# A change to a kernel

A Trainium2 kernel in Tile for eight cores. Each change is traced through the code before it is run; then its result is given, and at the end why.

## The inputs

From the reference program:

~~~python
D_MODEL = 1024
BATCH = 1
SEQ = 512
DEPTH = 1
CHUNK = 64
NORM_EPS = 1e-6
N_HEADS_A = 4
HEAD_DIM_A = 128
KEY_DIM_A = N_HEADS_A * HEAD_DIM_A
VAL_DIM_A = N_HEADS_A * HEAD_DIM_A
CONV_WIDTH = 4
CONV_DIM = 2 * KEY_DIM_A + VAL_DIM_A
N_Q_HEADS_B = 8
N_KV_HEADS_B = 2
GQA_GROUP = N_Q_HEADS_B // N_KV_HEADS_B
HEAD_DIM_B = 64
Q_DIM_B = N_Q_HEADS_B * HEAD_DIM_B
KV_DIM_B = N_KV_HEADS_B * HEAD_DIM_B
WINDOW = 128
WINDOW_CHUNKS = WINDOW // CHUNK
IN_PROJ_WIDTHS = (CONV_DIM, VAL_DIM_A, N_HEADS_A, N_HEADS_A, Q_DIM_B, KV_DIM_B, KV_DIM_B, D_MODEL, D_MODEL)
IN_PROJ_DIM = sum(IN_PROJ_WIDTHS)
N_EXPERT_GROUPS = 4
EXPERTS_PER_GROUP = 4
N_EXPERTS = N_EXPERT_GROUPS * EXPERTS_PER_GROUP
TOP_K_IN_GROUP = 2
D_FF_EXPERT = 256
kernel_name = "hybrid_deltanet_swa_hmoe_block"
_drawn_inputs = setup_float32
def setup_float32(seed: int = 0) -> dict:
    key = jax.random.key(0)
    ks = jax.random.split(key, 20)
    f32 = jnp.float32
    L = DEPTH
    def dense(k, shape, fan_in):
        return jax.random.normal(k, shape, f32) * fan_in ** -0.5
    def gain(k, shape):
        return 1.0 + 0.02 * jax.random.normal(k, shape, f32)
    dt = jnp.exp(jax.random.uniform(ks[5], (L, N_HEADS_A), f32, jnp.log(1e-3), jnp.log(1e-1)))
    return {
        "x": jax.random.normal(ks[0], (BATCH, SEQ, D_MODEL), f32),
        "norm_mix_w": gain(ks[1], (L, D_MODEL)),
        "w_in": dense(ks[2], (L, D_MODEL, IN_PROJ_DIM), D_MODEL),
        "conv_w": dense(ks[3], (L, CONV_WIDTH, CONV_DIM), CONV_WIDTH),
        "a_log": jnp.log(jax.random.uniform(ks[4], (L, N_HEADS_A), f32, 1.0, 16.0)),
        "dt_bias": dt + jnp.log(-jnp.expm1(-dt)),
        "delta_norm_w": gain(ks[6], (L, HEAD_DIM_A)),
        "sinks": 0.5 * jax.random.normal(ks[7], (L, N_Q_HEADS_B), f32),
        "w_out_a": dense(ks[8], (L, VAL_DIM_A, D_MODEL), VAL_DIM_A),
        "w_out_b": dense(ks[9], (L, Q_DIM_B, D_MODEL), Q_DIM_B),
        "w_out": dense(ks[10], (L, D_MODEL, D_MODEL), D_MODEL),
        "norm_ffn_w": gain(ks[11], (L, D_MODEL)),
        "w_router_group": dense(ks[12], (L, D_MODEL, N_EXPERT_GROUPS), D_MODEL),
        "b_router_group": 0.01 * jax.random.normal(ks[13], (L, N_EXPERT_GROUPS), f32),
        "w_router_expert": dense(ks[14], (L, D_MODEL, N_EXPERTS), D_MODEL),
        "b_router_expert": 0.01 * jax.random.normal(ks[15], (L, N_EXPERTS), f32),
        "w_gate": dense(ks[16], (L, N_EXPERTS, D_MODEL, D_FF_EXPERT), D_MODEL),
        "w_up": dense(ks[17], (L, N_EXPERTS, D_MODEL, D_FF_EXPERT), D_MODEL),
        "w_down": dense(ks[18], (L, N_EXPERTS, D_FF_EXPERT, D_MODEL), D_FF_EXPERT),
        "norm_final_w": gain(ks[19], (D_MODEL,)),
    }
def setup_float32(seed=0):
    import zlib
    import numpy as np
    out = dict(_drawn_inputs(seed))
    spreads = {}
    factors = {'norm_mix_w': 2.678,
     'delta_norm_w': 12.297,
     'sinks': 64.0,
     'b_router_group': 54.081,
     'b_router_expert': 38.696,
     'norm_final_w': 8.067,
     'norm_ffn_w': 8.0}
    for name, (base, spread) in spreads.items():
        noise = np.random.default_rng([zlib.crc32(name.encode()), seed]).standard_normal(out[name].shape)
        drawn = base * np.exp(spread * noise) if base else spread * noise
        out[name] = __import__('jax').numpy.asarray(drawn.astype(out[name].dtype))
    for name, factor in factors.items():
        out[name] = (out[name] * factor).astype(out[name].dtype)
    return out
def setup_inputs():
    return {k: jnp.asarray(v).astype(jnp.bfloat16) for k, v in setup_float32(0).items()}
~~~

## The kernel

This version passes the check below. Parts that the changes do not touch are left out, as marked.

~~~python
from concourse import mybir
import concourse.bass as bass
import numpy as np
import ml_dtypes
from concourse.libnrt import get_dma_mask_from_physical, logical_to_physical_core_id
f32 = mybir.dt.float32
f16 = mybir.dt.float16
bf = mybir.dt.bfloat16
A = mybir.AluOpType
AF = mybir.ActivationFunctionType
AX = mybir.AxisListType
NEG = -1e30
CAP = 32
def input_shard_spec():
    r8 = ("core_a", "core_b", "hbm")
    return {
        "a_log": (None, ("core_a", "core_b")),
        "dt_bias": (None, ("core_a", "core_b")),
        "sinks": (None, r8),
        "w_gate": (None, r8, None, None),
        "w_up": (None, r8, None, None),
        "w_down": (None, r8, None, None),
    }
def _consts():
# ... lines 25 to 28 left out
    tri = same & (i[:, None] <= i[None, :])
    ind = ch[:, None] == np.arange(2)[None, :]
    strict = same & (i[:, None] > i[None, :])
# ... lines 32 to 41 left out
    return np.concatenate([ident, tri, same, strict, b8.T, b8, strict & ~near, ind, i[:, None] >= CAP, np.tile(np.arange(64)[None, :] + 1, (128, 1)), dm, dm0], axis=1).astype(ml_dtypes.bfloat16)
def kernel(tc, ins, outs):
    nc = tc.nc
    V, S, G, T, Y = nc.vector, nc.scalar, nc.gpsimd, nc.tensor, nc.sync
# ... lines 46 to 54 left out
    with tc.sbuf_pool(name="sb", bufs=1) as pool, tc.sbuf_pool(name="tmp", bufs=3) as tmp:
# ... lines 56 to 59 left out
        SHARE = {"g16": "xs0", "PT": "xs2", "zg": "wv", "sg2": "xs1", "qx": "xs2", "AT": "xs2x", "X": "wk", "kd": "sg1", "sg0": "wv", "wu": "xs3", "st": "wnb", "NT": "M", "N": "MT", "N2": "M2", "N2T": "M2T",
                 "Yy": "F", "F2": "Q", "zs": "eU"}
        PERSIST = set("rG rB rO rX0 rX1 nfr rC rY0 rY1 rY2 rY3 rF0 rF1 cb cf wob woa wo nw wr br wgu wdn onesb eps id16 xo ob4 yb16 wrf brf".split())
        def sb(shape, dt, name=None):
            cnt[0] += 1
            if name is None:
                nb = int(np.prod(shape[1:])) * (4 if dt == f32 else 2)
                return tmp.tile(shape, dt, name=f"t{cnt[0]}", tag=f"tmp{nb}", bufs=4 if nb == 2048 else 3)
            if name in PERSIST:
                return pool.tile(shape, dt, name=name)
            return cur[0].tile(shape, dt, name=name, tag=SHARE.get(name, name))
        def behind(a, b):
            tc.add_manual_dep(a.ins, b.ins.name, mybir.DependencyInfo(mybir.DependencyClass.NoSync, mybir.DependencyReason.DATA), reason="issue order")
        def chain(*i):
            for a, b in zip(i, i[1:]):
                behind(b, a)
        def ps(dt=f32, tag="c"):
            cnt[0] += 1
            n = 512 if dt == f32 else 1024
            return pp[2].tile([128, n], dt, name=f"p{cnt[0]}", tag=f"bank_{tag}", bufs=pp[1][tag])
# ... lines 80 to 86 left out
        wz0 = pool.tile([128, 512], bf, name="wz0")
# ... lines 88 to 91 left out
        with tc.collective(replica_groups=[list(range(8))],
# ... lines 93 to 170 left out
            onesb = sb([128, 128], bf, "onesb")
# ... lines 172 to 178 left out
            id16 = sb([128, 128], f16, "id16")
            V.tensor_copy(out=id16[:], in_=idb)
            hx = [sb([128, 515], f16, f"hx{n}") for n in range(3)]
            for n in range(3):
# ... lines 183 to 187 left out
            P = sb([128, 4, 256], f16, "P")
# ... lines 189 to 194 left out
            for _ in range(7):
                T.matmul(pw[:], wz0[:, 0:128], wz0[:], start=True, stop=True)
            pw = ps()
            for k in range(8):
                T.matmul(pw[:, k:k + 1], wnr[0:1, k * 128:k * 128 + 128], onesb[0:1, 0:1], start=True, stop=True)
            wnc = sb([128, 8], f32, "wnc")
            V.tensor_scalar(out=wnc[:], in0=pw[:, 0:8], scalar1=1.0 / 16, scalar2=None, op0=A.mult)
            eps16 = sb([128, 1], f32, "eps16")
            V.memset(eps16[:], 1e-6 / 256)
            def square(t):
                junk = sb([128, 1024], f16)
                if t in (0, 2):
                    return S.activation(junk[:], xs[t][:], AF.Square, accum_out=ssq[:, t:t + 1])
                else:
                    return V.scalar_tensor_tensor(out=junk[:], in0=xs[t][:], scalar=1.0, in1=xs[t][:], op0=A.mult, op1=A.mult, accum_out=ssq[:, t:t + 1])
            def transp(h):
                pk = [ps(tag="cf"[h]) for _ in range(4)]
                for i in range(2):
                    t = 2 * h + i
                    for k in range(8):
                        T.matmul(pk[k // 2][:, (k % 2) * 256 + i * 128:(k % 2) * 256 + i * 128 + 128], xs[t][:, k * 128:k * 128 + 128], idb, start=True, stop=True)
                return pk
            def evac(h, pk):
                v_, s_ = [], []
                for j in range(4):
                    dst, src = hT[:, 2 * j:2 * j + 2, h * 256:h * 256 + 256], pk[j][:].rearrange("p (k c) -> p k c", k=2)
                    if j % 2 == 0:
                        v_.append(V.tensor_tensor(out=dst, in0=src, in1=wnc[:, 2 * j:2 * j + 2].unsqueeze(2).to_broadcast([128, 2, 256]), op=A.mult))
                    else:
                        for k in range(2):
                            s_.append(S.mul(dst[:, k, :], src[:, k, :], wnc[:, 2 * j + k:2 * j + k + 1]))
                return v_, s_
            sq_ = [square(t) for t in range(3)]
            junk = sb([128, 1024], f16)
            sq3 = V.scalar_tensor_tensor(out=junk[:, 0:512], in0=xs[3][:, 0:512], scalar=1.0, in1=xs[3][:, 0:512], op0=A.mult, op1=A.mult, accum_out=ssq[:, 3:4])
            sq4 = S.activation(junk[:, 512:1024], xs[3][:, 512:1024], AF.Square, accum_out=ssq[:, 4:5])
            sq5 = V.tensor_tensor(out=ssq[:, 3:4], in0=ssq[:, 3:4], in1=ssq[:, 4:5], op=A.add)
            r1 = S.activation(rsd[:], ssq[:, 0:4], AF.Ln, bias=eps16[:], scale=1.0 / (1024 * 256))
            r2 = S.activation(rsd[:], rsd[:], AF.Exp, scale=-0.5)
            pk0 = transp(0)
            ev0 = evac(0, pk0)
            D = sb([128, 4, 128], f16, "Dd")
# ... lines 237 to 239 left out
            prs = ps(tag="f")
            mrs = T.matmul(prs[:], onesb[:], D[:].rearrange("p i c -> p (i c)"), start=True, stop=True)
            crs = V.tensor_copy(out=rsB[:], in_=prs[:])
            chain(sq_[0], sq_[2], sq4, r1, r2, *ev0[1], *ev1[1])
            chain(sq_[1], sq3, sq5, *ev0[0], *ds, ev1[0][0], crs, ev1[0][1])
            pe = {"r": [mrs]}
            sinkf = sb([128, 1], f32, "sinkf")
            V.tensor_copy(out=sinkf[:], in_=sc[:, 2:3])
            dtf = sb([128, 1], f32, "dtf")
            V.tensor_copy(out=dtf[:], in_=sc[:, 1:2])
            nea = sb([128, 1], f32, "nea")
            S.activation(nea[:], sc[:, 0:1], AF.Exp)
            V.tensor_scalar(out=nea[:], in0=nea[:], scalar1=-1.0, scalar2=None, op0=A.mult)
            dnf = sb([128, 1], f32, "dnf")
            dg = sb([128, 12, 128], f16, "dg")
            for n in (1, 2, 0):
                for j in range(4):
                    (V if n == 1 and j % 2 == 0 else G).tensor_scalar(out=dg[:, n * 4 + j, :], in0=id16[:], scalar1=cw[:, n, j:j + 1], scalar2=None, op0=A.mult)
            slI = sb([128, 128], bf, "slI")
            G.tensor_scalar(out=slI[:], in0=idb, scalar1=pcs[:, 0:1], scalar2=None, op0=A.mult)
            f2 = "p t c -> p (t c)"
            def hk(k):
                return hT[:, k, :]
            def htok(t, k):
                return hT[:, k, t * 128:t * 128 + 128]
            def proj(w, tag):
                p = ps(tag=tag)
                for k in range(8):
                    T.matmul(p[:], w(k), hk(k), start=(k == 0), stop=(k == 7))
                return p
            def sigm(src, out):
                e = sb([128, 512], f32)
                S.activation(e[:], src, AF.Exp, scale=-1.0)
                S.activation(e[:], e[:], AF.Ln, bias=1.0)
                S.activation(out, e[:], AF.Exp, scale=-1.0)
            R = {}
            def conv(n, w, tag):
                p = proj(w, tag)
                V.tensor_tensor(out=hx[n][:, 3:515], in0=p[:], in1=rsB[:], op=A.mult)
                yield
                p2 = ps(tag=tag)
                for j in range(4):
                    T.matmul(p2[:], dg[:, n * 4 + j, :], hx[n][:, j:j + 512], start=(j == 0), stop=(j == 3))
                s = sb([128, 512], f32, f"sg{n}")
                sigm(p2[:], s[:])
                o = sb([128, 512], f16, f"cv{n}")
                V.tensor_tensor(out=o[:], in0=p2[:], in1=s[:], op=A.mult)
                R[n] = o
                yield
            def bcol(c):
                return c.unsqueeze(2).to_broadcast([128, 4, 128])
            def expo(l, tag):
                p = ps(tag=tag)
                for n in range(2):
                    T.matmul(p[:], l, R["DT"][n][:].rearrange(f2), start=(n == 0), stop=(n == 1))
                return p
            def hilo(x, nm):
                n = x.shape[1]
                o = sb([128, 2 * n], f16, nm)
                V.tensor_copy(out=o[:, 0:n], in_=x)
                V.tensor_tensor(out=o[:, n:2 * n], in0=x, in1=o[:, 0:n], op=A.subtract)
                return o
            def bc(m):
                return m.unsqueeze(1).to_broadcast([128, 4, 128])
            def mat(nm):
                return sb([128, 4, 128], f16, nm)
            def th_ab():
# ... lines 307 to 313 left out
                V.tensor_tensor(out=yab[:, 4:8], in0=pabv[:, 1, :], in1=rsd[:], op=A.mult)
                V.tensor_scalar(out=yab[:, 4:8], in0=yab[:, 4:8], scalar1=dtf[:, 0:1], scalar2=None, op0=A.add)
                vbs = sb([128, 4, 64], f16, "vbs")
                R["vb"] = vbs
                aab = sb([128, 8], f32, "aab")
                V.scalar_tensor_tensor(out=aab[:], in0=yab[:], scalar=-1.0, in1=yab[:], op0=A.mult, op1=A.min)
                S.activation(aab[:], aab[:], AF.Exp)
                S.activation(aab[:], aab[:], AF.Ln, bias=1.0)
                spl = sb([128, 8], f32, "spl")
                V.scalar_tensor_tensor(out=spl[:], in0=yab[:], scalar=0.0, in1=aab[:], op0=A.max, op1=A.add)
                gl = sb([128, 4], f32, "gl")
                V.tensor_scalar(out=gl[:], in0=spl[:, 4:8], scalar1=nea[:, 0:1], scalar2=None, op0=A.mult)
                gs = hilo(gl[:], "gs")
                DT = [mat("DG0"), mat("DG1")]
                for t in range(4):
                    for n in range(2):
                        V.tensor_scalar(out=DT[n][:, t, :], in0=tri, scalar1=gs[:, 4 * n + t:4 * n + t + 1], scalar2=None, op0=A.mult)
                R["DT"] = DT
                nsp = sb([128, 4], f32, "nsp")
                G.tensor_scalar(out=nsp[:], in0=spl[:, 0:4], scalar1=-1.0, scalar2=None, op0=A.mult)
                yield
                eL = sb([128, 512], f32, "eU")
                for n in range(2):
                    pL = ps()
                    for i in range(2):
                        for m in range(2):
                            pe.setdefault("L", []).append(T.matmul(pL[:, i * 128:i * 128 + 128], DT[m][:, 2 * n + i, :], strict, start=(m == 0), stop=(m == 1)))
                    for i in range(2):
                        t = 2 * n + i
# ... lines 343 to 374 left out
            def th_k(h):
                tk = slice(h * 256, h * 256 + 256)
                ts = (2 * h, 2 * h + 1)
                def half(nm):
                    if nm not in hm_:
                        hm_[nm] = mat(nm)
                    return hm_[nm]
                def bc2(m):
                    return m.unsqueeze(1).to_broadcast([128, 2, 128])
                def mm(*terms):
                    p = ps()
                    for i, t in enumerate(ts):
                        for n, (l, r) in enumerate(terms):
                            lt = id16[:] if l is None else l[:, t, :]
                            rt = id16[:] if r is None else r[:, t, :]
                            T.matmul(p[:, i * 128:i * 128 + 128], lt, rt, start=(n == 0), stop=(n == len(terms) - 1))
                    return p
                def ev(p, nm, eng, plus=None):
                    m = half(nm)
                    dst = m[:, 2 * h:2 * h + 2, :].rearrange(f2)
                    if plus is not None:
                        V.tensor_tensor(out=dst, in0=p[:, 0:256], in1=plus[:, 2 * h:2 * h + 2, :].rearrange(f2), op=A.add)
                    elif eng == "v":
                        V.tensor_copy(out=dst, in_=p[:, 0:256])
                    else:
                        S.copy(dst, p[:, 0:256])
                    return m
# ... lines 402 to 409 left out
                e = sb([128, 256], f32)
                S.activation(e[:], p2[:, 0:256], AF.Exp, scale=-1.0)
                S.activation(e[:], e[:], AF.Ln, bias=1.0)
                S.activation(e[:], e[:], AF.Exp, scale=-1.0)
                kr = sb([128, 256], f16)
                V.tensor_tensor(out=kr[:], in0=p2[:, 0:256], in1=e[:], op=A.mult)
# ... lines 416 to 418 left out
                p = ps()
                T.matmul(p[:, 0:256], onesb[:], sq[:], start=True, stop=True)
                r = sb([128, 256], f32)
                S.activation(r[:], p[:, 0:256], AF.Ln, bias=eps[:])
                rr = sb([128, 256], f16)
                S.activation(rr[:], r[:], AF.Exp, scale=-0.5)
                V.tensor_tensor(out=kT[:, tk], in0=kr[:], in1=rr[:], op=A.mult)
                yield
                pkk = ps()
                for i, t in enumerate(ts):
                    T.matmul(pkk[:, i * 128:i * 128 + 128], kT[:, t * 128:t * 128 + 128], kT[:, t * 128:t * 128 + 128], start=True, stop=True)
                L16 = half("L16")
                Lh = L16[:, 2 * h:2 * h + 2, :]
                V.scalar_tensor_tensor(out=Lh.rearrange(f2), in0=pkk[:, 0:256], scalar=-1.0, in1=R["eL"][:, tk], op0=A.mult, op1=A.mult)
                ptr = ps(f16)
                for i, t in enumerate(ts):
# ... lines 435 to 438 left out
                V.tensor_tensor(out=MT[:, hs_, :], in0=ptr[:, 0:256].rearrange("p (t c) -> p t c", t=2), in1=bc2(b8t), op=A.mult)
                G.tensor_tensor(out=IM[:, hs_, :], in0=M[:, hs_, :], in1=bc2(id16[:]), op=A.add)
                G.tensor_tensor(out=Lo[:, hs_, :], in0=Lh, in1=bc2(b8n), op=A.mult)
                yield
# ... lines 443 to 445 left out
                F = ev(mm((M2, M2T), (None, None)), "F", "s")
                Q = ev(mm((M2T, IM)), "Q", "v", IM)
# ... lines 448 to 451 left out
                NT = ev(mm((Lo, S8)), "NT", "s")
                N = ev(mm((S8, Lo)), "N", "v")
# ... lines 454 to 460 left out
                yield
                hm_["S64"] = R["S64"]
                ev(mm((Q8, F2)), "S64", "vs"[h])
                yield
            def th_v():
# ... lines 466 to 468 left out
                X = sb([128, 4, 256], f16, "X")
                kd = sb([128, 4, 2, 128], f16, "kd")
                ptk = ps(f16, "f")
                for t in range(4):
                    T.transpose(ptk[:, t * 128:t * 128 + 128], kT[:, t * 128:t * 128 + 128], id16[:])
                kn = mat("kn")
                S.copy(kn[:].rearrange(f2), ptk[:, 0:512])
                for e in range(2):
                    G.tensor_tensor(out=kd[:, :, e, :], in0=kn[:], in1=bcol(ex[:, 12 + 4 * e:16 + 4 * e]), op=A.mult)
                V.tensor_tensor(out=X[:, :, 0:128], in0=kn[:], in1=ex[:, 4:8].unsqueeze(2).to_broadcast([128, 4, 128]), op=A.mult)
                yield
                ptk2 = ps(f16, "f")
                for t in range(4):
                    T.transpose(ptk2[:, t * 128:t * 128 + 128], vT[:, t * 128:t * 128 + 128], id16[:])
                V.tensor_tensor(out=X[:, :, 128:256], in0=ptk2[:, 0:512].rearrange("p (t c) -> p t c", t=4),
                                in1=ex[:, 0:4].unsqueeze(2).to_broadcast([128, 4, 128]), op=A.mult)
                R["X"], R["kd"] = X, kd
                yield
            def th_q():
                yield from conv(0, lambda k: wq[:, k, :], "f")
                qT, kT = R[0], R[1]
                sqq = sb([128, 512], bf, "sqq")
                V.scalar_tensor_tensor(out=sqq[:], in0=qT[:], scalar=128 * 128 * 1e-6, in1=qT[:], op0=A.mult, op1=A.mult)
                R["sqq"] = sqq
                pR = expo(onesb[:], "f")
                eG = sb([128, 512], f16, "eG")
                S.activation(eG[:], pR[:], AF.Exp)
                pQ = expo(strict, "f")
                eQ = mat("eQ")
                S.activation(eQ[:].rearrange(f2), pQ[:], AF.Exp)
                eQm = mat("eQm")
                G.tensor_tensor(out=eQm[:], in0=eQ[:], in1=bc(tri), op=A.mult)
                yield
                pqk = ps(tag="f")
                for t in range(4):
                    T.matmul(pqk[:, t * 128:t * 128 + 128], kT[:, t * 128:t * 128 + 128], qT[:, t * 128:t * 128 + 128], start=True, stop=True)
                qk = mat("qk")
                V.tensor_tensor(out=qk[:].rearrange(f2), in0=pqk[:], in1=eQm[:].rearrange(f2), op=A.mult)
                R["qk"] = qk
                yield
                qd = sb([128, 512], f16, "qd")
                G.tensor_tensor(out=qd[:], in0=qT[:], in1=eG[:], op=A.mult)
                R["qd"] = qd
                yield
            def th_z():
                V.tensor_copy(out=dnf[:], in_=dnw[:])
                zs = sb([128, 512], f32, "zs")
                zt = R["fill"][0]
                sigm(zt[:], zs[:])
                zg = sb([128, 512], f32, "zg")
                V.scalar_tensor_tensor(out=zg[:], in0=zt[:], scalar=dnf[:, 0:1], in1=zs[:], op0=A.mult, op1=A.mult)
                R["zg"] = zg
                yield
            def th_b():
# ... lines 523 to 525 left out
                yield
                vb2 = sb([128, 4, 2, 64], f16, "vb2")
                for n in range(2):
                    G.tensor_scalar(out=vb2[:, :, n, :], in0=R["vb"][:], scalar1=pcs[:, 1 + n:2 + n], scalar2=None, op0=A.mult)
                yield
                mx = sb([128, 4], f32, "mx")
                pS_ = [ps(tag="f"), ps(tag="f")]
                for t in range(4):
                    o = pS_[t // 2][:, (t % 2) * 192:(t % 2) * 192 + 192]
                    T.matmul(o, qbT[:, t * 128:t * 128 + 128], kbp[:, t * 128:t * 128 + 192], start=True, stop=False)
                    T.matmul(o, slI[:], dm0b if t == 0 else dmb, start=False, stop=True)
                for n in range(2):
                    V.tensor_reduce(out=mx[:, 2 * n:2 * n + 2], in_=pS_[n][:, 0:384].rearrange("p (t c) -> p t c", t=2), axis=AX.X, op=A.max)
                yield
                nm = sb([128, 4], f32, "nm")
                V.tensor_scalar(out=nm[:], in0=mx[:], scalar1=sinkf[:, 0:1], scalar2=-1.0, op0=A.max, op1=A.mult)
                den = sb([128, 8], f32, "den")
                for t in range(4):
                    S.activation(P[:, t, 64:256], pS_[t // 2][:, (t % 2) * 192:(t % 2) * 192 + 192], AF.Exp, bias=nm[:, t:t + 1], accum_out=den[:, t:t + 1])
                S.activation(den[:, 4:8], nm[:], AF.Exp, bias=sinkf[:, 0:1])
                V.tensor_tensor(out=den[:, 0:4], in0=den[:, 0:4], in1=den[:, 4:8], op=A.add)
                V.reciprocal(out=den[:, 0:4], in_=den[:, 0:4])
                for t in range(4):
                    V.tensor_scalar(out=P[:, t, 64:256], in0=P[:, t, 64:256], scalar1=den[:, t:t + 1], scalar2=None, op0=A.mult)
                yield
                pPT = ps(f16, "f")
                for t in range(4):
                    for n in range(2):
                        if t == 0 and n == 0:
                            continue
                        T.transpose(pPT[:, (2 * t + n) * 128:(2 * t + n) * 128 + 128], P[:, t, n * 128:n * 128 + 128], id16[:])
                PT = sb([128, 8, 128], f16, "PT")
                S.copy(PT[:, 1:4, :].rearrange(f2), pPT[:, 128:512])
                V.tensor_copy(out=PT[:, 4:8, :].rearrange(f2), in_=pPT[:, 512:1024])
                yield
                pob = ps(tag="f")
                for t in range(4):
                    if t:
                        T.matmul(pob[:, t * 128:t * 128 + 128], vb2[:, t - 1, :, :].rearrange("p a b -> p (a b)"), PT[:, 2 * t, :], start=True, stop=False)
                    T.matmul(pob[:, t * 128:t * 128 + 128], vb2[:, t, :, :].rearrange("p a b -> p (a b)"), PT[:, 2 * t + 1, :], start=(t == 0), stop=True)
                ob = sb([128, 512], f16, "ob")
                V.tensor_copy(out=ob[:], in_=pob[:])
                inc = cc.remote_dma_broadcast_einops(rB[:], ob[:], remote_sem=cc.sems[1], rearrange="R p (S c) -> S p R c")
                cc.wait_inc(cc.sems[1], inc, acquire=[rB[:]])
                yield
            def th_g():
                g16 = sb([128, 8, 2, 64], f16, "g16")
                for j in range(2):
                    gt = R["fill"][1 + j]
                    e = sb([128, 512], f32)
                    S.activation(e[:], gt[:], AF.Exp, scale=-1.0)
                    S.activation(e[:], e[:], AF.Ln, bias=1.0)
                    S.activation(g16[:, :, j, :], e[:].rearrange("p (r c) -> p r c", r=8), AF.Exp, scale=-1.0)
                    yield
                inc = cc.remote_dma_broadcast_einops(rG[:], g16[:].rearrange("p s j c -> p (s j c)"), remote_sem=cc.sems[0], rearrange="R p (S c) -> S p R c")
                cc.wait_inc(cc.sems[0], inc, acquire=[rG[:]])
                yield
            def th_d():
                S64, X, kd, qk, qd = (R[n] for n in ("S64", "X", "kd", "qk", "qd"))
                cd = R["ab"][1]
                wu = sb([128, 4, 256], f16, "wu")
                for n in range(2):
                    p = ps()
                    for t in range(2):
                        T.matmul(p[:, t * 256:t * 256 + 256], S64[:, 2 * n + t, :], X[:, 2 * n + t, :], start=True, stop=True)
                    if n == 0:
                        V.tensor_copy(out=wu[:, 0:2, :].rearrange(f2), in_=p[:])
                    else:
                        S.copy(wu[:, 2:4, :].rearrange(f2), p[:])
                AT = sb([128, 4, 2, 128], f16, "AT")
                for n in range(2):
                    p = ps()
                    for t in range(2):
                        T.matmul(p[:, t * 256:t * 256 + 256], wu[:, 2 * n + t, 0:128], kd[:, 2 * n + t, :, :].rearrange("p e c -> p (e c)"), start=True, stop=True)
                    dst = AT[:, 2 * n:2 * n + 2, :, :].rearrange("p t e c -> p (t e c)")
                    if n == 0:
                        V.tensor_copy(out=dst, in_=p[:])
                    else:
                        S.copy(dst, p[:])
                st = sb([128, 8, 128], f16, "st")
                pse = [ps(), ps()]
                R["fill"] = []
                def fill():
                    for w in (lambda k: wz[:, k, :], lambda k: wg[:, k, 0:128], lambda k: wg[:, k, 128:256]):
                        p = ps(tag="f")
                        for k in range(8):
                            yield T.matmul(p[:], w(k), hk(k), start=(k == 0), stop=(k == 7))
                        raw = sb([128, 512], f16, f"raw{len(R['fill'])}")
                        S.copy(raw[:], p[:])
                        o = sb([128, 512], f16, f"fill{len(R['fill'])}")
                        G.tensor_tensor(out=o[:], in0=raw[:], in1=rsB[:], op=A.mult)
                        R["fill"].append(o)
                fl_ = fill()
                for c in range(7):
                    t, e = c // 2, c % 2
                    sl = pse[e][:, t * 128:t * 128 + 128]
                    m = T.matmul(sl, kd[:, t, e, :], wu[:, t, 128:256], start=True, stop=(c == 0))
                    if c == 0:
                        V.tensor_copy(out=st[:, 1, :], in_=sl)
                    else:
                        m = T.matmul(sl, AT[:, t, e, :], st[:, c, :], start=False, stop=True)
                        behind(m, last)
                        V.scalar_tensor_tensor(out=st[:, c + 1, :], in0=st[:, c, :], scalar=cd[:, c:c + 1], in1=sl, op0=A.mult, op1=A.add)
                    last = m
                    for _ in range(3):
                        f_ = next(fl_, None)
                        if f_ is not None:
                            behind(f_, last)
                            last = f_
                for _ in fl_:
                    pass
                pRT = ps()
                for t in range(4):
                    T.matmul(pRT[:, t * 128:t * 128 + 128], wu[:, t, 0:128], qk[:, t, :], start=True, stop=True)
                RT = sb([128, 512], f16, "RT")
                V.tensor_tensor(out=RT[:], in0=qd[:], in1=pRT[:], op=A.add)
                oa = sb([128, 512], f16, "oa")
                pO = [ps(), ps()]
                yield
                for n in range(2):
                    tk = slice(n * 256, n * 256 + 256)
                    for i in range(2):
                        t = 2 * n + i
                        T.matmul(pO[n][:, i * 128:i * 128 + 128], wu[:, t, 128:256], qk[:, t, :], start=True, stop=False)
                        for e in range(2):
                            c = 2 * t + e
                            if c:
                                T.matmul(pO[n][:, (c % 4) * 64:(c % 4) * 64 + 64], st[:, c, :], RT[:, c * 64:c * 64 + 64], start=False, stop=(e == 1))
                    so = sb([128, 256], bf)
                    S.activation(so[:], pO[n][:, 0:256], AF.Square)
                    pn = ps()
                    T.matmul(pn[:, 0:256], onesb[:], R["sqq"][:, tk], start=True, stop=False)
                    T.matmul(pn[:, 0:256], onesb[:], so[:], start=False, stop=True)
                    og = sb([128, 256], f32)
                    V.tensor_tensor(out=og[:], in0=pO[n][:, 0:256], in1=R["zg"][:, tk], op=A.mult)
                    rs = sb([128, 256], f32)
                    S.activation(rs[:], pn[:, 0:256], AF.Ln, bias=epq[:], scale=1.0 / 128)
                    S.activation(rs[:], rs[:], AF.Exp, scale=-0.5)
                    V.tensor_tensor(out=oa[:, tk], in0=og[:], in1=rs[:], op=A.mult)
                    yield
                inc = cc.remote_dma_broadcast_einops(rO[:], oa[:], remote_sem=cc.sems[2], rearrange="R p (S c) -> S p R c")
                cc.wait_inc(cc.sems[2], inc, acquire=[rO[:]])
                yield
            def th_y():
                rBv = rB[:].rearrange("p (h e) c -> p h e c", e=2)
                ob4 = sb([128, 4, 64], f16, "ob4")
                G.tensor_tensor(out=ob4[:], in0=rBv[:, :, 0, :], in1=rBv[:, :, 1, :], op=A.add)
                pyb = ps(tag="f")
                for d in range(8):
                    for h in range(4):
                        T.matmul(pyb[:, d * 64:d * 64 + 64], wob[:, h, d * 128:d * 128 + 128], ob4[:, h, :], start=(h == 0), stop=(h == 3))
                yb = sb([128, 512], f16, "yb16")
                V.tensor_tensor(out=yb[:].rearrange("p (d c) -> p d c", d=8), in0=pyb[:].rearrange("p (d c) -> p d c", d=8), in1=rGv[:, 8:16, :], op=A.mult)
                R["yb"] = yb
                wrf = sb([128, 8, 20], f32, "wrf")
                G.tensor_copy(out=wrf[:], in_=wr[:])
                brf = sb([64, 20], f32, "brf")
                G.tensor_copy(out=brf[:], in_=br[:])
                R["wrf"], R["brf"] = wrf, brf
                yield
            rGv = rG[:].rearrange("p r (j c) -> p (r j) c", j=2)
            th = {n: f() for n, f in (("k", lambda: th_k(0)), ("l", lambda: th_k(1)), ("a", th_ab), ("v", th_v), ("q", th_q), ("z", th_z), ("b", th_b), ("g", th_g), ("d", th_d), ("y", th_y))}
            for n in "k a l k l a k l k l a a k l k l k l k l k l k l k l v b v q v q v b b q q q d b z b b d g d g d g y".split():
                next(th[n], None)
                if len(pe) == 7:
                    chain(*pe[0], *pe["r"], *pe["a"], *pe[1], *pe["c0"], *pe["c1"], *pe["L"])
                    pe["done"] = 1
            p1.__exit__(None, None, None)
            pp[0].__exit__(None, None, None)
            pp[0] = tc.psum_pool(name="ps2", bufs=8, reuse_waits="tile")
            pp[1:] = [{"c": 3, "f": 3, "a0": 1, "a1": 1}, pp[0].__enter__()]
            p2 = tc.sbuf_pool(name="p2", bufs=1, reuse_waits="tile")
            cur[0] = p2.__enter__()
            yb = R["yb"]
            mT = sb([128, 512], f16, "mT")
            for n in range(2):
# ... lines 702 to 705 left out
                ya = sb([128, 256], f16)
                sl = slice(n * 256, n * 256 + 256)
                V.tensor_tensor(out=ya[:].rearrange("p (d c) -> p d c", d=4), in0=pya[:, 0:256].rearrange("p (d c) -> p d c", d=4), in1=rGv[:, 4 * n:4 * n + 4, :], op=A.mult)
                V.tensor_tensor(out=mT[:, sl], in0=ya[:], in1=yb[:, sl], op=A.add)
            d8 = "p (d c) -> p d c"
            sq = sb([128, 512], bf, "sq")
            xw = sb([128, 8, 64], f32, "xw")
            xh = sb([128, 8, 64], f16, "xh")
            for n in range(2):
                px = ps(tag="cf"[n])
                for i in range(4):
                    d = 4 * n + i
                    T.matmul(px[:, i * 64:i * 64 + 64], xo[:, d * 128:d * 128 + 128], idb[:, 0:64], start=True, stop=False)
                    for k in range(8):
                        T.matmul(px[:, i * 64:i * 64 + 64], wo[:, k, d * 128:d * 128 + 128], mT[:, k * 64:k * 64 + 64], start=False, stop=(k == 7))
                def s1():
                    S.activation(sq[:, n * 256:n * 256 + 256], px[:, 0:256], AF.Square)
                def v1():
                    V.tensor_tensor(out=xw[:, 4 * n:4 * n + 4, :], in0=px[:, 0:256].rearrange(d8, d=4), in1=nw[:, 0, 4 * n:4 * n + 4].unsqueeze(2).to_broadcast([128, 4, 64]), op=A.mult)
                    V.tensor_copy(out=xh[:, 4 * n:4 * n + 4, :], in_=xw[:, 4 * n:4 * n + 4, :])
# ... lines 726 to 734 left out
            for _ in range(8):
                T.matmul(pwm[:], mT[:, 0:128], sq[:], start=True, stop=True)
            S.activation(rt[:, 8:9], plg[0:64, 32:33], AF.Ln, bias=eps[0:64, :], scale=1.0 / 1024)
            S.activation(rt[:, 8:9], rt[:, 8:9], AF.Exp, scale=-0.5)
            ptk = ps(f16)
            for d in range(8):
# ... lines 741 to 743 left out
            lg = sb([64, 20], f32, "lg")
            V.scalar_tensor_tensor(out=lg[:], in0=plg[0:64, 0:20], scalar=rt[:, 8:9], in1=R["brf"][:], op0=A.mult, op1=A.add)
            V.tensor_reduce(out=rt[:, 0:1], in_=lg[:, 0:4], axis=AX.X, op=A.max)
            mask = sb([64, 4], bf, "mask")
            V.tensor_scalar(out=mask[:], in0=lg[:, 0:4], scalar1=rt[:, 0:1], scalar2=None, op0=A.is_equal)
            S.mul(xk[:, 512:1024], ptk[0:64, 512:1024], rt[:, 8:9])
            ppos = ps(tag="f")
            T.matmul(ppos[0:64, 0:4], tri[0:64, 0:64], mask[:], start=True, stop=True)
            posm = sb([64, 4], f32, "posm")
            V.tensor_tensor(out=posm[:], in0=ppos[0:64, 0:4], in1=mask[:], op=A.mult)
# ... lines 754 to 756 left out
            def dispatch(b):
                c = hs[b].shape[4]
                o = 0 if b == 0 else CAP
                for n in range(2):
                    p = ps(tag="cf"[n])
                    for k in range(4):
                        mm = T.matmul(p[:, k * 4 * c:k * 4 * c + 4 * c].rearrange("p (g c) -> p g c", g=4), xk[:, (4 * n + k) * 128:(4 * n + k) * 128 + 128], oha[:, :, o:o + c], start=True, stop=True)
                    src = p[:, 0:16 * c].rearrange("p (k g c) -> p g k c", k=4, g=4)
                    dst = hs[b][:, :, 0, 4 * n:4 * n + 4, :]
                    if n == 0:
                        V.tensor_copy(out=dst, in_=src)
                    else:
                        S.copy(dst, src)
                    V.tensor_copy(out=hs[b][:, :, 1, 4 * n:4 * n + 4, :], in_=dst)
                inc = cc.remote_dma_broadcast_einops(rX[b][:], hs[b][:].rearrange("p g e k c -> p (g e k c)"), remote_sem=cc.sems[3 + b], rearrange="R p (S c) -> S p R c")
# ... lines 772 to 800 left out
            NT_ = 4
            SL = 16
# ... lines 803 to 811 left out
            def bank(i):
                return fb["ps"][i] if fb else ps(tag="cf"[i])
            def scratch(n_, dt, nm):
                if not fb:
                    return sb([128, n_], dt)
                if nm not in fb:
                    fb[nm] = sb([128, n_], dt, "fb_" + nm)
                return fb[nm]
            def cbt(b, c):
                r0 = b * CAP
                t_ = sb([128, 2, 8, c], f16, f"cb{b}")
                for e in range(2):
                    p = bank(e)
                    for r_ in range(8):
                        T.matmul(p[:, r_ * c:r_ * c + c], rC[r0:r0 + c, r_, e:e + 1].to_broadcast([c, 128]), id16[r0:r0 + c, r0:r0 + c], start=True, stop=True)
                    V.tensor_copy(out=t_[:, e, :, :].rearrange("p r c -> p (r c)"), in_=p[:, 0:8 * c])
                return t_
# ... lines 829 to 870 left out
            def ret(t):
                inc = cc.remote_dma_broadcast_einops(rY[t][:], yo[t][:], remote_sem=cc.sems[6 + t], rearrange="R (S p) c -> S (R p) c")
                cc.wait_inc(cc.sems[6 + t], inc, acquire=[rY[t][:]])
# ... lines 874 to 880 left out
            W = sb([128, NT_, 64], bf, "W")
# ... lines 882 to 888 left out
            ET = mybir.EngineType
            rv = nc.values_load(fl[0:1, 0:1], engines=(ET.PE, ET.DVE, ET.Activation), min_val=0, max_val=1)
            with tc.If(rv):
                fb["ps"] = [ps(tag="c"), ps(tag="f")]
# ... lines 893 to 938 left out
    def __enter__(self):
        return self
    def __exit__(self, *a):
        return False
~~~

## The check

Each version is built for the chip and then run in the instruction-level simulator with its race detector on. The run must end, and the outputs must be finite and agree with the reference within bounds. A version can fail by a data race, a semaphore race, a deadlock, NaN or inf, wrong values, a read of memory that it has not written, or a refusal by the build. The simulator fills memory that was never written with NaN and refuses most reads of bytes that still belong to an earlier tile. Tile gives a tile its slot at its first write; tiles of one tag take their slots in the order in which the code first writes them, while other ready work may be reordered; a deadlock over slots is found when the kernel is built.

## Change 1, to the kernel above

~~~diff
--- before.py
+++ after.py
@@ -255,6 +255,8 @@
             for n in (1, 2, 0):
                 for j in range(4):
                     (V if n == 1 and j % 2 == 0 else G).tensor_scalar(out=dg[:, n * 4 + j, :], in0=id16[:], scalar1=cw[:, n, j:j + 1], scalar2=None, op0=A.mult)
+            ntri = sb([128, 128], bf, "ntri")
+            G.tensor_scalar(out=ntri[:], in0=tri, scalar1=1.0, scalar2=30000.0, op0=A.subtract, op1=A.mult)
             slI = sb([128, 128], bf, "slI")
             G.tensor_scalar(out=slI[:], in0=idb, scalar1=pcs[:, 0:1], scalar2=None, op0=A.mult)
             f2 = "p t c -> p (t c)"
@@ -487,23 +489,25 @@
             def th_q():
                 yield from conv(0, lambda k: wq[:, k, :], "f")
                 qT, kT = R[0], R[1]
+                pR = expo(onesb[:], "f")
+                eG = sb([128, 512], f16, "eG")
+                S.activation(eG[:], pR[:], AF.Exp)
+                pQ = ps(tag="f")
+                T.matmul(pQ[:], idb, bc(ntri[:]), start=True, stop=False)
+                for n in range(2):
+                    T.matmul(pQ[:], strict, R["DT"][n][:].rearrange(f2), start=False, stop=(n == 1))
+                eQm = mat("eQ")
+                S.activation(eQm[:].rearrange(f2), pQ[:], AF.Exp)
+                yield
+                pqk = ps(tag="f")
+                for t in range(4):
+                    T.matmul(pqk[:, t * 128:t * 128 + 128], kT[:, t * 128:t * 128 + 128], qT[:, t * 128:t * 128 + 128], start=True, stop=True)
+                qk = mat("qk")
+                qk_ = V.tensor_tensor(out=qk[:].rearrange(f2), in0=pqk[:], in1=eQm[:].rearrange(f2), op=A.mult)
+                behind(qk_, R["AT0"])
                 sqq = sb([128, 512], bf, "sqq")
                 V.scalar_tensor_tensor(out=sqq[:], in0=qT[:], scalar=128 * 128 * 1e-6, in1=qT[:], op0=A.mult, op1=A.mult)
                 R["sqq"] = sqq
-                pR = expo(onesb[:], "f")
-                eG = sb([128, 512], f16, "eG")
-                S.activation(eG[:], pR[:], AF.Exp)
-                pQ = expo(strict, "f")
-                eQ = mat("eQ")
-                S.activation(eQ[:].rearrange(f2), pQ[:], AF.Exp)
-                eQm = mat("eQm")
-                G.tensor_tensor(out=eQm[:], in0=eQ[:], in1=bc(tri), op=A.mult)
-                yield
-                pqk = ps(tag="f")
-                for t in range(4):
-                    T.matmul(pqk[:, t * 128:t * 128 + 128], kT[:, t * 128:t * 128 + 128], qT[:, t * 128:t * 128 + 128], start=True, stop=True)
-                qk = mat("qk")
-                V.tensor_tensor(out=qk[:].rearrange(f2), in0=pqk[:], in1=eQm[:].rearrange(f2), op=A.mult)
                 R["qk"] = qk
                 yield
                 qd = sb([128, 512], f16, "qd")
@@ -535,7 +539,10 @@
                     T.matmul(o, qbT[:, t * 128:t * 128 + 128], kbp[:, t * 128:t * 128 + 192], start=True, stop=False)
                     T.matmul(o, slI[:], dm0b if t == 0 else dmb, start=False, stop=True)
                 for n in range(2):
-                    V.tensor_reduce(out=mx[:, 2 * n:2 * n + 2], in_=pS_[n][:, 0:384].rearrange("p (t c) -> p t c", t=2), axis=AX.X, op=A.max)
+                    m_ = V.tensor_reduce(out=mx[:, 2 * n:2 * n + 2], in_=pS_[n][:, 0:384].rearrange("p (t c) -> p t c", t=2), axis=AX.X, op=A.max)
+                    if n == 0:
+                        yield
+                behind(m_, R["AT0"])
                 yield
                 nm = sb([128, 4], f32, "nm")
                 V.tensor_scalar(out=nm[:], in0=mx[:], scalar1=sinkf[:, 0:1], scalar2=-1.0, op0=A.max, op1=A.mult)
@@ -573,37 +580,18 @@
                 for j in range(2):
                     gt = R["fill"][1 + j]
                     e = sb([128, 512], f32)
-                    S.activation(e[:], gt[:], AF.Exp, scale=-1.0)
-                    S.activation(e[:], e[:], AF.Ln, bias=1.0)
-                    S.activation(g16[:, :, j, :], e[:].rearrange("p (r c) -> p r c", r=8), AF.Exp, scale=-1.0)
+                    x_ = S.activation(e[:], gt[:], AF.Exp, scale=-1.0)
+                    if j and "so" in R:
+                        behind(x_, R["so"])
+                    G.tensor_scalar(out=e[:], in0=e[:], scalar1=1.0, scalar2=None, op0=A.add)
+                    V.reciprocal(out=g16[:, :, j, :], in_=e[:].rearrange("p (r c) -> p r c", r=8))
                     yield
                 inc = cc.remote_dma_broadcast_einops(rG[:], g16[:].rearrange("p s j c -> p (s j c)"), remote_sem=cc.sems[0], rearrange="R p (S c) -> S p R c")
                 cc.wait_inc(cc.sems[0], inc, acquire=[rG[:]])
                 yield
             def th_d():
-                S64, X, kd, qk, qd = (R[n] for n in ("S64", "X", "kd", "qk", "qd"))
+                S64, X, kd = (R[n] for n in ("S64", "X", "kd"))
                 cd = R["ab"][1]
-                wu = sb([128, 4, 256], f16, "wu")
-                for n in range(2):
-                    p = ps()
-                    for t in range(2):
-                        T.matmul(p[:, t * 256:t * 256 + 256], S64[:, 2 * n + t, :], X[:, 2 * n + t, :], start=True, stop=True)
-                    if n == 0:
-                        V.tensor_copy(out=wu[:, 0:2, :].rearrange(f2), in_=p[:])
-                    else:
-                        S.copy(wu[:, 2:4, :].rearrange(f2), p[:])
-                AT = sb([128, 4, 2, 128], f16, "AT")
-                for n in range(2):
-                    p = ps()
-                    for t in range(2):
-                        T.matmul(p[:, t * 256:t * 256 + 256], wu[:, 2 * n + t, 0:128], kd[:, 2 * n + t, :, :].rearrange("p e c -> p (e c)"), start=True, stop=True)
-                    dst = AT[:, 2 * n:2 * n + 2, :, :].rearrange("p t e c -> p (t e c)")
-                    if n == 0:
-                        V.tensor_copy(out=dst, in_=p[:])
-                    else:
-                        S.copy(dst, p[:])
-                st = sb([128, 8, 128], f16, "st")
-                pse = [ps(), ps()]
                 R["fill"] = []
                 def fill():
                     for w in (lambda k: wz[:, k, :], lambda k: wg[:, k, 0:128], lambda k: wg[:, k, 128:256]):
@@ -616,24 +604,52 @@
                         G.tensor_tensor(out=o[:], in0=raw[:], in1=rsB[:], op=A.mult)
                         R["fill"].append(o)
                 fl_ = fill()
+                last = [None]
+                def put(m):
+                    if last[0] is not None:
+                        behind(m, last[0])
+                    last[0] = m
+                def fills(n):
+                    for _ in range(n):
+                        f_ = next(fl_, None)
+                        if f_ is not None:
+                            put(f_)
+                wu = sb([128, 4, 256], f16, "wu")
+                for n in range(2):
+                    p = ps()
+                    for t in range(2):
+                        put(T.matmul(p[:, t * 256:t * 256 + 256], S64[:, 2 * n + t, :], X[:, 2 * n + t, :], start=True, stop=True))
+                    if n == 0:
+                        V.tensor_copy(out=wu[:, 0:2, :].rearrange(f2), in_=p[:])
+                    else:
+                        S.copy(wu[:, 2:4, :].rearrange(f2), p[:])
+                fills(4)
+                AT = sb([128, 4, 2, 128], f16, "AT")
+                for n in range(2):
+                    p = ps()
+                    for t in range(2):
+                        put(T.matmul(p[:, t * 256:t * 256 + 256], wu[:, 2 * n + t, 0:128], kd[:, 2 * n + t, :, :].rearrange("p e c -> p (e c)"), start=True, stop=True))
+                    dst = AT[:, 2 * n:2 * n + 2, :, :].rearrange("p t e c -> p (t e c)")
+                    if n == 0:
+                        R["AT0"] = V.tensor_copy(out=dst, in_=p[:])
+                    else:
+                        S.copy(dst, p[:])
+                fills(5)
+                yield
+                qk, qd = R["qk"], R["qd"]
+                st = sb([128, 8, 128], f16, "st")
+                pse = [ps(), ps()]
                 for c in range(7):
                     t, e = c // 2, c % 2
                     sl = pse[e][:, t * 128:t * 128 + 128]
-                    m = T.matmul(sl, kd[:, t, e, :], wu[:, t, 128:256], start=True, stop=(c == 0))
+                    put(T.matmul(sl, kd[:, t, e, :], wu[:, t, 128:256], start=True, stop=(c == 0)))
                     if c == 0:
                         V.tensor_copy(out=st[:, 1, :], in_=sl)
                     else:
-                        m = T.matmul(sl, AT[:, t, e, :], st[:, c, :], start=False, stop=True)
-                        behind(m, last)
+                        put(T.matmul(sl, AT[:, t, e, :], st[:, c, :], start=False, stop=True))
                         V.scalar_tensor_tensor(out=st[:, c + 1, :], in0=st[:, c, :], scalar=cd[:, c:c + 1], in1=sl, op0=A.mult, op1=A.add)
-                    last = m
-                    for _ in range(3):
-                        f_ = next(fl_, None)
-                        if f_ is not None:
-                            behind(f_, last)
-                            last = f_
-                for _ in fl_:
-                    pass
+                    fills(2)
+                fills(99)
                 pRT = ps()
                 for t in range(4):
                     T.matmul(pRT[:, t * 128:t * 128 + 128], wu[:, t, 0:128], qk[:, t, :], start=True, stop=True)
@@ -652,7 +668,7 @@
                             if c:
                                 T.matmul(pO[n][:, (c % 4) * 64:(c % 4) * 64 + 64], st[:, c, :], RT[:, c * 64:c * 64 + 64], start=False, stop=(e == 1))
                     so = sb([128, 256], bf)
-                    S.activation(so[:], pO[n][:, 0:256], AF.Square)
+                    R["so"] = S.activation(so[:], pO[n][:, 0:256], AF.Square)
                     pn = ps()
                     T.matmul(pn[:, 0:256], onesb[:], R["sqq"][:, tk], start=True, stop=False)
                     T.matmul(pn[:, 0:256], onesb[:], so[:], start=False, stop=True)
@@ -685,7 +701,7 @@
                 yield
             rGv = rG[:].rearrange("p r (j c) -> p (r j) c", j=2)
             th = {n: f() for n, f in (("k", lambda: th_k(0)), ("l", lambda: th_k(1)), ("a", th_ab), ("v", th_v), ("q", th_q), ("z", th_z), ("b", th_b), ("g", th_g), ("d", th_d), ("y", th_y))}
-            for n in "k a l k l a k l k l a a k l k l k l k l k l k l k l v b v q v q v b b q q q d b z b b d g d g d g y".split():
+            for n in "k a l k l a k l k l a a k l k l k l k l k l k l k l v b v q v q v b b q d b q q d z b b d d b g g d g y".split():
                 next(th[n], None)
                 if len(pe) == 7:
                     chain(*pe[0], *pe["r"], *pe["a"], *pe[1], *pe["c0"], *pe["c1"], *pe["L"])
~~~

### Trace

**Step 1. The hunks in order.**
- Setup: a new `ntri` [128,128] bf16, written by GpSimd from `tri`.
- `th_q`: `sqq` moves after `qk`. `expo(strict)` becomes an open-coded group with an extra `idb` × `ntri` matmul, and the GpSimd mask is dropped. `eQm` takes tag `eQ`, and `qk_` is ordered behind `R["AT0"]`.
- `th_b`: a yield between the two reduces; the second is ordered behind `R["AT0"]`.
- `th_g`: Ln/Exp replaced by a GpSimd add and a VectorE reciprocal; for j=1 the first Exp goes behind `R["so"]`.
- `th_d`: fill generator moved up; `put` chains the PE instructions; fills are 4, 5, 2 per step, then 99; one new yield; `qk` and `qd` are read later.
- `R["so"]` recorded, and a new schedule string.

**Step 2. `ntri` and the masked exponent.** `op0=A.subtract, op1=A.mult` with 1.0 and 30000.0 gives 0 where `tri` is 1, and -30000 (rounded to bf16) where it is 0. The operands are SBUF, legal for GpSimd. The matmul `T.matmul(pQ[:], idb, bc(ntri[:]), start=True, stop=False)` puts `ntri[i,j]` at row i, column t*128+j for all four t. The old mask was `bc(tri)` at the same indices. The two `strict` matmuls use `start=False` and add. The first covers all 512 columns, so every bit is set before the adds. Where the mask is 1, the added term is exactly 0; elsewhere exp of about -30000 is 0 in f16. The values match the old product.

**Step 3. Shape of that matmul.** The moving operand is [128,4,128] with a zero step and the output is [128,512]: 512 elements each, one full bank. Does a builder check demand equal ranks? `dispatch` reshapes its output to three dims for a three-dim moving operand; elsewhere in the printed lines operands are flattened. No printed line shows a rank check, and the Trainium skill does not say. For the hardware, element steps within a partition are legal, including zero, and the moving limit of 128×512 is met. This stays a residual doubt, not a finding.

**Step 4. Generator counts.** Does each name exist when read? The tail of the string is `v b v q v q v b b q d b q q d z b b d d b g g d g y`.
- q: `conv` yields twice, then three more: five needed, five present. q4 holds `behind(qk_, R["AT0"])`, and d1 precedes it.
- b: seven needed with the new yield. b1, then b2 and b3 before d1, b4 directly after. b4 runs the second reduce and reads `R["AT0"]`, already set. b5, b6 and b7 finish.
- d: five needed, five present. d2 reads `R["qk"]` and `R["qd"]`, set by q4 and q5.
- z comes after d2, where `fills(99)` has completed all three `R["fill"]` entries. `zg` is set before d3 reads it.
- g1 and g2 come after d3 and d4, so `R["so"]` is the n=1 activation. g3 sends, then y reads `rG`.
`R["sqq"]` is set in q4 and read in d3. The counts agree.

**Step 5. The fills.** The generator yields 24 matmuls. `fills(4)` takes 0 to 3 of weight 0. `fills(5)` takes 4 to 7, then resumes into the raw copy and GpSimd multiply, allocates the second bank and yields matmul 8. Seven trips of `fills(2)` take 14 more, 9 to 22. `fills(99)` takes the last and runs the last copy. Each accumulation owns its own bank, so interleaved chain matmuls in `c` banks do not clear its bits.

**Step 6. The state chain in `pse`.** Trip c=0 does `kd` × `wu` with stop, and `st[:,1]` is copied. Trip c=1 uses `pse[1]` columns 0–127: start, then `AT` × `st[:,1]`. Trip c=3 uses `pse[1]` columns 128–255. Its start clears the bits of the bank, but group 1 is already closed. `put` now chains the opening matmul too, so a start cannot fall between an earlier group's pair. Trip c=6 uses `pse[0]` columns 384–511. The values stay those of the old recurrence.

**Step 7. Can the manual orders close a cycle over slots?** `transp` keeps four banks of one tag live before any evacuation, for c and for f, so each tag has at least four; eight banks give exactly four each. Tag f is first written as `pS_[0]`, `pS_[1]`, `pR`, `pQ`, fill 0, fill 1, `pqk`, fill 2. Both `pS_` stay held until the exponentials in b5, which depend on the second reduce, which follows AT0. AT0 follows the AT matmul, which follows the first four fill 0 matmuls. So fill 0 must get a slot without `pS_`. It gets that of `pR`, freed by the `eG` activation, which depends on `DT` only. Slots come from the free pool, so the order of holders does not force `pS_[0]`. Fill 1 takes the slot of `pQ`, freed by the `eQm` activation. `pqk` takes that of fill 0, freed by its raw copy. Fill 2 takes `pqk`'s, freed by `qk_`, which is ordered behind AT0. No edge comes back.

**Step 8. The c tag.** `wu` and AT banks are freed by their copies. `pse` takes two, `pRT` one, `pO[0]` one. `pn` and `pO[1]` then reuse `pse` slots, released after c=6, or `pRT` after `RT`. `qk` is needed by `pRT`, and no matmul before it needs `pRT`. Closed by `qk, qd = R["qk"], R["qd"]` sitting after the yield with both produced upstream.

**Step 9. The x_ order.** For j=1 the Exp follows the last Square on ScalarE. The Square depends on `pO[1]`, not on any gate. `e` has 2048 bytes, four slots in `tmp`; g1 and g2 need one each, with earlier ones released by `sigm`. Nothing upstream awaits g2.

**Step 10. The new gate arithmetic.** `e` is exp(-x); GpSimd adds 1 in place in SBUF; `V.reciprocal` writes [128,8,64] f16 from [128,8,64] f32. This is sigmoid. The norm gain is scaled by 2.678 and the weights by fan-in, so gate inputs are of a few units and exp stays far from overflow. The removed Ln and Exp carried only tracked dependencies, and Tile regenerates the cross-engine waits. `g16` bytes are fully written by j=0 and j=1 before the broadcast in g3.

**Step 11. Tags and space.** `eQ` keeps one holder and `eQm` disappears, saving 1 KiB; `ntri` adds 256 bytes. `zg` still follows `sg0` under `wv`, and `PT`, `wu`, `AT`, `st` keep their earlier order. Remote sends still go `ob`, `oa`, `g16` on semaphores 1, 2, 0, each with its own wait.

**Step 12. Weighing.** No fault was met. The riskiest new access is fill 0 claiming an f bank while `pS_` is held behind AT0; `S.activation(eG[:], pR[:], AF.Exp)` frees the bank that closes it. The rank of the broadcast operand in step 3 is the remaining doubt. Left-out parts of `th_b`, `th_v` and the first pool's bank table are not shown. The forecast is that the version passes.

Verdict before the run: it passes the check (chance of passing: 82 in 100).

### Result

The version was refused by the build.

~~~text
ValueError: Not accumulating in float32! This might be a precision bug. Fix or silence `with nc.allow_low_precision(reason=...):`
~~~

## Trying a fix

The message says that an instruction whose result the builder wants in float32 has a narrower output; it names no line. The likely one is new in `th_g`: `V.reciprocal(out=g16[:, :, j, :], ...)` reads the f32 tile `e` and writes `g16`, made as f16. The kernel's other printed reciprocal writes `den`, an f32 tile, and passed. The two `tensor_reduce` calls of `th_b` write `mx`, f32, and every printed `accum_out` is f32; plain `tensor_scalar` calls with f16 or bf16 outputs were already accepted. Step 10 checked the shapes and values of this reciprocal, not its output type. A repair can take the reciprocal in float32 and narrow afterwards. `e` can hold it in place, as `den` does, and a copy then rounds into the strided `g16` view, with no new tile. No other printed reciprocal needs it.

~~~diff
--- before.py
+++ after.py
@@ -585,5 +585,6 @@
                         behind(x_, R["so"])
                     G.tensor_scalar(out=e[:], in0=e[:], scalar1=1.0, scalar2=None, op0=A.add)
-                    V.reciprocal(out=g16[:, :, j, :], in_=e[:].rearrange("p (r c) -> p r c", r=8))
+                    V.reciprocal(out=e[:], in_=e[:])
+                    V.tensor_copy(out=g16[:, :, j, :], in_=e[:].rearrange("p (r c) -> p r c", r=8))
                     yield
                 inc = cc.remote_dma_broadcast_einops(rG[:], g16[:].rearrange("p s j c -> p (s j c)"), remote_sem=cc.sems[0], rearrange="R p (S c) -> S p R c")
~~~

The reciprocal now has float32 on both sides, and a VectorE copy narrows it to the f16 gate, so the refused form is gone. No tile, slot or semaphore is added; `e` is only held through one more tracked read. If this was the refused line, the broadcast matmul of `ntri`, written earlier in the code, was already accepted. The risk is a later fault it hid: slots under the new orders, or space. Chance of passing: 82 in 100.

The patched version passed the check.

The run confirms that a float32 reciprocal in `e` followed by a narrowing copy is accepted, and nothing hidden behind the refusal failed; the patched version was not run on a chip. The patch meets the builder's rule and adds one VectorE instruction per gate; a copy on ScalarE or GpSimd was open too. It repairs no value: the Trainium skill's page on VectorE says that the engine computes in fp32, a reciprocal sums nothing, and the gate is rounded to float16 in both forms. The patch only quiets the precision guard. "`e` is only held through one more tracked read" leaves out that the reciprocal now also writes `e`. "every printed `accum_out` is f32" claims too much: `den` is, but no printed line declares `ssq`.

## Why change 1 failed

The rule, borne out by the refusal and the passing run, is that the builder wants a VectorE reciprocal to write float32, unless the code silences the guard as the message offers; a plain copy may narrow the result. Before the change the gate ended in `S.activation(g16[:, :, j, :], ..., AF.Exp, scale=-1.0)`, and the builder accepts an activation into that float16 tile. In the patched version the gate still ends in float16, and the outputs stay within the bounds.

On a chip. The build refuses this version, so no program exists and nothing reaches a chip.

The trace in hindsight. Step 10 went wrong. It noted that "`V.reciprocal` writes [128,8,64] f16 from [128,8,64] f32" and concluded "This is sigmoid", checking only the value and the range of the exponential. It assumed that a reciprocal may take the float16 destination that an activation had taken. The check lists a refusal by the build among the ways to fail, and no printed line of the version before the change had a reciprocal into `f16`, so that output was an operand to question.

Step 12 therefore wrote "No fault was met", which is false, and ranked the wrong places. The bank that `pR` frees for fill 0 and the rank of `bc(ntri[:])` concern lines that the patched version keeps and that passed. The counts of yields and of fill matmuls in steps 4 and 5 hold on recount.

To carry over. When a change replaces a ScalarE activation by `V.reciprocal`, check the dtype of the output tile: the build refuses a reciprocal into float16 even where the activation wrote the same tile freely. Take it in float32 and narrow with a copy, or, where the rounding is intended, use the `nc.allow_low_precision` that the message names.
